# A change to a kernel

A Trainium2 kernel in raw Bass for eight cores. Each change is traced through the code before it is run; then its result is given, and at the end why.

## The inputs

From the reference program:

~~~python
D_MODEL = 1024
BATCH = 8
SEQ = 4096
DEPTH = 1
HEAD_DIM = 64
MIX_WIDTH = D_MODEL
ATT_WIDTH = MIX_WIDTH // 2
CONV_WIDTH = MIX_WIDTH - ATT_WIDTH
N_ATT_HEADS = ATT_WIDTH // HEAD_DIM
N_CONV_GROUPS = CONV_WIDTH // HEAD_DIM
N_GROUPS = N_ATT_HEADS + N_CONV_GROUPS
CONV_K = 3
D_FF = 256 * ((8 * D_MODEL // 3 + 255) // 256)
Q_BLOCK = 128
N_MOD = 9
EPS = 1e-6
IN_COLS = 3 * ATT_WIDTH + N_ATT_HEADS + 3 * CONV_WIDTH
def setup_inputs(seed: int = 0) -> dict:
    key = jax.random.key(seed)
    ks = jax.random.split(key, 20)
    f32 = jnp.float32
    D = D_MODEL
    def nrm(k, shape, fan_in):
        return jax.random.normal(k, shape, f32) * (fan_in ** -0.5)
    def gain(k, n):
        return 1.0 + 0.02 * jax.random.normal(k, (n,), f32)
    return {
        "x": jax.random.normal(ks[0], (BATCH, SEQ, D), f32),
        "c": jax.random.normal(ks[1], (BATCH, D), f32),
        "ada_w": nrm(ks[2], (D, N_MOD * D), D),
        "ada_b": 0.02 * jax.random.normal(ks[3], (N_MOD * D,), f32),
        "norm1_g": gain(ks[4], D),
        "ffn1_w_gate": nrm(ks[5], (D, D_FF), D),
        "ffn1_w_up": nrm(ks[6], (D, D_FF), D),
        "ffn1_w_down": nrm(ks[7], (D_FF, D), D_FF),
        "norm2_g": gain(ks[8], D),
        "w_in": nrm(ks[9], (D, IN_COLS), D),
        "forget_bias": 3.0 + 3.0 * jax.random.uniform(ks[10], (N_ATT_HEADS,), f32),
        "conv_w": nrm(ks[11], (CONV_K, CONV_WIDTH), CONV_K),
        "group_norm_g": gain(ks[12], MIX_WIDTH),
        "w_out": nrm(ks[13], (MIX_WIDTH, D), MIX_WIDTH),
        "norm3_g": gain(ks[14], D),
        "ffn2_w_gate": nrm(ks[15], (D, D_FF), D),
        "ffn2_w_up": nrm(ks[16], (D, D_FF), D),
        "ffn2_w_down": nrm(ks[17], (D_FF, D), D_FF),
        "final_g": gain(ks[18], D),
    }
~~~

## The kernel

This version passes the check below. Parts that the changes do not touch are left out, as marked.

~~~python
from contextlib import ExitStack
import numpy as np
import concourse.bass as bass
import concourse.mybir as mybir
from concourse.bass_utils import run_bass_kernel_spmd
F32 = mybir.dt.float32
BF16 = mybir.dt.bfloat16
AF = mybir.ActivationFunctionType
ALU = mybir.AluOpType
NB = 8
TB = 512
NFC = 22
# ... lines 13 to 20 left out
IN_UNITS = [(0, 256), (256, 256), (512, 256), (768, 256), (1024, 256), (1280, 264),
            (1544, 256), (1800, 256), (2056, 256), (2312, 256), (2568, 256), (2824, 256)]
IN_ORDER = (4, 5, 0, 1, 2, 3, 8, 10, 6, 9, 11, 7)
class Eng:
# ... lines 25 to 27 left out
    def wait_ge(self, sem, n):
        if n > self.seen.get(id(sem), 0):
            self.e.wait_ge(sem, n)
            self.seen[id(sem)] = n
# ... lines 32 to 44 left out
        before = self.until.get(b)
# ... lines 46 to 49 left out
    def tile(self, name):
        return self.banks[self.bank[name]]
WIDE = (0, 1, 2, 3, 4, 5, 6, 7)
FRING = (6, 7)
EARLY = 4
FRING4 = (2, 6, 3, 7)
def build_program():
    nc = bass.Bass("TRN2", target_bir_lowering=False)
    def din(name, shape):
# ... lines 59 to 65 stand in the diff
    w1u_d = din("w1u", [11, 128, 2048])
    w1d_d = din("w1d", [16, 128, 1536])
    win_d = din("win", [12, 128, 2112])
    wout_d = din("wout", [4, 128, 2048])
    w2g_d = din("w2g", [11, 128, 2048])
    w2u_d = din("w2u", [11, 128, 2048])
    w2d_d = din("w2d", [16, 128, 1536])
    out_d = nc.dram_tensor("outc", [NB, 128, 8 * TB], F32, kind="ExternalOutput")
# ... lines 74 to 82 left out
    hm_d = dscr("hms", [NB, 128, 8 * TB])
    with ExitStack() as st:
        base = [nc.sbuf_base + (-nc.sbuf_base) % 64]
        def at(name, off, shape, dt):
            return nc.alloc_sbuf_tensor_at(name, shape, dt, offset=off)
# ... lines 88 to 91 left out
        def sem(name):
            return st.enter_context(nc.semaphore(name))
# ... lines 94 to 96 left out
        KT = at("KT", o_arena, [128, 4, 8 * TB], BF16)
# ... lines 98 to 108 left out
        xb = [at(f"xb{k}", o_xb + 16384 * k, [128, 8, TB], F32) for k in range(2)]
        hT = at("hT", room(8192), [128, 8, TB], BF16)
        o_act = room(22528)
        actT = at("actT", o_act, [128, 12, TB], BF16)
        hF = at("hF", o_act + 12288, [128, 8, TB], BF16)
# ... lines 114 to 120 stand in the diff
        csb = at("csb", o_pt, [128, TB], F32)
        y1 = [at(f"y1{k}", o_pt + 2048 + 2048 * k, [128, TB], F32) for k in range(2)]
# ... lines 123 to 134 stand in the diff
        ident_b = at("ident_b", room(256), [128, 128], BF16)
        mean_b = at("mean_b", room(256), [128, 128], BF16)
        blk_b = at("blk_b", room(256), [128, 128], BF16)
# ... lines 138 to 142 left out
        scol = at("scol", room(32), [128, 8], F32)
# ... lines 144 to 156 left out
        sp_ = at("sp", room(128), [128, 4, 8], F32)
        hist = at("hist", room(32), [128, 4, 2], F32)
        assert base[0] <= nc.sbuf_usable_end, (base[0], nc.sbuf_usable_end)
        pbanks = [st.enter_context(nc.psum_tensor(f"pb{k}", [128, 512], F32)) for k in range(8)]
        d_w1 = [sem(f"d_w1{k}") for k in range(22)]
        d_wc1 = [sem(f"d_wc{k}") for k in range(NSLOT1)]
        d_ws1 = [sem(f"d_wsa{k}") for k in range(NSLOT1)]
        d_ws = [sem(f"d_wsb{k}") for k in range(NSLOT)]
# ... lines 165 to 177 stand in the diff
        pe_done = sem("pe_done")
        p_const, p_ones = sem("p_const"), sem("p_ones")
        a_scol, a_sq, a_ln, a_rs = sem("a_scol"), sem("a_sq"), sem("a_ln"), sem("a_rs")
        a_h1, a_h2, a_h3 = sem("a_h1"), sem("a_h2"), sem("a_h3")
        a_silu, a_th, a_csb, a_bsb, a_y1 = sem("a_silu"), sem("a_th"), sem("a_csb"), sem("a_bsb"), sem("a_y1")
        a_gsq, a_gln, a_grs, a_q, a_v = sem("a_gsq"), sem("a_gln"), sem("a_grs"), sem("a_q"), sem("a_v")
        a_gcs, a_gcl, a_gcr = sem("a_gcs"), sem("a_gcl"), sem("a_gcr")
        a_ez, a_ez2, a_f, a_p = sem("a_ez"), sem("a_ez2"), sem("a_f"), sem("a_p")
        v_ada, v_modc, v_mods = sem("v_ada"), sem("v_modc"), sem("v_mods")
# ... lines 187 to 189 left out
        v_yT, v_k, v_z, v_v, v_cum, v_g = sem("v_yT"), sem("v_k"), sem("v_z"), sem("v_v"), sem("v_cum"), sem("v_g")
        v_bias, v_po, v_out, v_f, v_gsq = sem("v_bias"), sem("v_po"), sem("v_out"), sem("v_f"), sem("v_gsq")
        G = Banks(pbanks)
# ... lines 193 to 215 left out
        def ada_at(i, t):
            if i == 0:
                return range(32 + 16 * min(t, 11) // 11, 32 + 16 * min(t + 1, 11) // 11)
            if i == 1:
                return range(48 + 32 * t // NFC, 48 + 32 * (t + 1) // NFC)
            t += NFC * (i - 3)
            return range(80 + 64 * max(0, t) // 88, min(144, 80 + 64 * max(0, t + 1) // 88))
        def later(i, t, n):
            return (i + (t + n) // NFC, (t + n) % NFC)
        HALF_AT = {}
        LOAD_AT = {}
        for i_ in range(NB):
            for t_ in range(NFC):
# ... lines 229 to 236 stand in the diff
            norm_no[name] = m
            sq_before[name] = 8 * m
        def tensor_program(e):
            pe = Eng(e)
            def open_group(name, sem, n, bank=None):
                before = G.take(name, G.next(WIDE) if bank is None else bank, sem, n)
                if before is not None:
                    pe.wait_ge(before[0], before[1])
                return G.tile(name)
            def close_group(mm, name):
                mm.then_inc(pe_done, 1)
                G.close(name)
# ... lines 249 to 253 left out
            def unit_used(name, group):
                unit_end[unit_no[name]] = G.end[group]
            def mod_half(n):
                v, hc = n // 2, n % 2
                pe.wait_ge(v_ada, 8 * n + 8)
                ps = open_group(("mod", v, hc), v_modc, n + 1)
                for f in range(4):
                    mm = e.matmul(ps[:, f:f + 1], mod_acc[n % 2][:, f * 128:(f + 1) * 128], ones_f[:, 0:1],
                                  start=True, stop=True)
                close_group(mm, ("mod", v, hc))
            def norm_stats(kind, i):
                m = norm_no[(kind, i)]
                ps = open_group((kind, i), a_ln, m + 1)
                for dc in range(8):
                    pe.wait_ge(a_sq, sq_before[(kind, i)] + dc + 1)
                    mm = e.matmul(ps[:], mean_b[:], sq[dc][:], start=(dc == 0), stop=(dc == 7))
                close_group(mm, (kind, i))
            def ffn1(i):
                for h, (f0, nf) in enumerate(FH):
                    for fc in range(f0, f0 + nf):
                        n = NFC * i + fc
                        for kind, W, sem in (("g1", W1g, a_silu), ("u1", W1u, v_act)):
                            if i == 0 and fc % 2 == 0:
                                pe.wait_ge(d_w1[fc + (kind == "u1")], 16)
                            ps = open_group((kind, i, fc), sem, n + 1)
                            for kc in range(8):
                                pe.wait_ge(a_h1, 8 * i + kc + 1)
                                mm = e.matmul(ps[:], W[:, fc, kc, :], hT[:, kc, :], start=(kc == 0), stop=(kc == 7))
# ... lines 282 to 288 left out
                    for dc in range(8):
                        m = 16 * i + 8 * h + dc
                        ps = open_group(("d1", i, h, dc), v_dn1, m + 1)
# ... lines 292 to 296 left out
                        for j in range(nf):
                            pe.wait_ge(v_act, NFC * i + f0 + j + 1)
                            mm = e.matmul(ps[:], dv[:, j, :], actT[:, j, :], start=(j == 0), stop=(j == nf - 1))
# ... lines 300 to 306 stand in the diff
            def in_proj(i):
                if i > 0:
# ... lines 309 to 311 left out
                for tt in range(4):
                    n = 4 * i + tt
                    for what, wv, nw, sem in (("v0", v0v, 256, a_v), ("v1", v1v, 264, v_v)):
                        ps = open_group((what, i, tt), sem, n + 1)
                        for kc in range(8):
                            if i == 0:
                                pe.wait_ge(a_h1, 8 * NB + kc + 1)
                            mm = e.matmul(ps[:, 0:nw], hT[:, kc, tt * 128:(tt + 1) * 128], wv[:, kc, :],
# ... lines 320 to 323 left out
                for u in range(4):
                    wname = ("in", i, u)
                    wv = unit(wname)[:, 0:2048].rearrange("p (k f) -> p k f", k=8)
                    for s_ in range(2):
                        j = 2 * (u % 2) + s_
                        ps = open_group(("qk", i, u, s_), a_q if u < 2 else v_k, 4 * i + j + 1)
                        for kc in range(8):
                            mm = e.matmul(ps[:], wv[:, kc, s_ * 128:(s_ + 1) * 128], hT[:, kc, :],
# ... lines 332 to 339 left out
                    if u == 2:
# ... lines 341 to 343 left out
                        mm = e.matmul(ps[:, 32:64], ones_f[:], sp_[:].rearrange("p a h -> p (a h)"),
                                      start=True, stop=True)
                        close_group(mm, ("cum", i))
                for cc in range(4):
                    for what, u0, sem in (("C", 8, a_csb), ("X", 10, v_u), ("B", 6, a_bsb)):
                        wname = ("in", i, u0 + cc // 2)
                        wv = unit(wname)[:, 0:2048].rearrange("p (k f) -> p k f", k=8)
                        ps = open_group((what, i, cc), sem, 4 * i + cc + 1)
                        for kc in range(8):
                            mm = e.matmul(ps[:], wv[:, kc, (cc % 2) * 128:(cc % 2 + 1) * 128], hT[:, kc, :],
# ... lines 354 to 356 left out
            def ffn2(i, rings):
                for h, (f0, nf) in enumerate(FH):
                    for j in range(nf):
                        fc = f0 + j
                        n = NFC * i + fc
                        for kind, sem in (("g2", v_sg), ("u2", v_act2)):
                            wname = (kind, i, fc // 2)
                            wv = unit(wname)[:, 0:2048].rearrange("p (k f) -> p k f", k=8)
                            ps = open_group((kind, i, fc), sem, n + 1, G.next(rings[-1]))
                            for kc in range(8):
                                pe.wait_ge(a_h3, 8 * i + kc + 1)
                                mm = e.matmul(ps[:], wv[:, kc, (fc % 2) * 128:(fc % 2 + 1) * 128], hF[:, kc, :],
# ... lines 369 to 373 left out
                    for dc in range(8):
                        wname = ("d2", i, h, dc)
                        dv = unit(wname)[:, 0:nf * 128].rearrange("p (j d) -> p j d", j=nf)
                        ps = open_group(("d2", i, h, dc), v_dn2, 16 * i + 8 * h + dc + 1, G.next(rings[-1]))
                        for j in range(nf):
                            pe.wait_ge(v_act2, NFC * i + f0 + j + 1)
                            mm = e.matmul(ps[:], dv[:, j, :], actT[:, j, :], start=(j == 0), stop=(j == nf - 1))
                            if j == nf - 1:
                                close_group(mm, ("d2", i, h, dc))
                                unit_used(wname, ("d2", i, h, dc))
                            yield ("d2", i, h, dc) if j == nf - 1 else None
# ... lines 385 to 391 stand in the diff
                    while done[0] < upto:
                        name = next(fgen)
                        done[0] += 1
                        if name is not None:
                            closed.setdefault(key, []).append(name)
                def qk(s):
                    pr, kb = steps[s]
                    dq = kb - 4 * i
# ... lines 400 to 406 stand in the diff
                        ps = open_group(("s", i, s, half), a_p, 2 * (step0(i) + s) + half + 1, 2 * t + half)
                        both.append(ps)
                    for half in range(2):
                        b0 = 64 * half
                        mm = e.matmul(both[half][:, n0:TB], KT[b0:b0 + 64, pr, kb * 128:(kb + 1) * 128],
                                      qT[b0:b0 + 64, pr, n0:TB], start=True, stop=(dq < 0))
                        if dq < 0:
                            close_group(mm, ("s", i, s, half))
                    if dq >= 0:
                        for half in range(2):
                            mm = e.matmul(both[half][:, n0:n0 + 128], ident_b[:], mask_b[:], start=False, stop=True)
                            close_group(mm, ("s", i, s, half))
                def pv(s):
                    pr, kb = steps[s]
                    n0 = max(0, kb - 4 * i) * 128
                    for half in range(2):
# ... lines 423 to 431 left out
                        mm = e.matmul(po[:, n0:TB], Vc[:, kb, pr, c0:c0 + 128], pt[(2 * s + half) % 6][:, n0:TB],
                                      start=(kb == 0), stop=(kb == nkb - 1))
                        if kb == nkb - 1:
                            close_group(mm, ("po", i, pr, half))
                def gn_att(pr):
                    if i == 0:
# ... lines 438 to 444 stand in the diff
                    mm = e.matmul(ps[:], wb_b[:], osq[1][:], start=False, stop=True)
                    close_group(mm, ("ga", i, pr))
                total = 528 - TAIL if i > 0 else 0
                if i == NB - 1:
# ... lines 449 to 458 stand in the diff
                    if s >= nkb and s % nkb == 2:
                        gn_att(s // nkb - 1)
# ... lines 461 to 466 left out
                last = len(steps)
# ... lines 468 to 470 left out
                if i > 0:
                    fill(total + TAIL, (i, last))
# ... lines 473 to 494 stand in the diff
                in_proj(i)
                rest = attention(i)
                out_proj(i)
            for n, name in enumerate(rest):
                if name is not None:
                    closed.setdefault((NB, -1), []).append(name)
                if n == 9:
                    norm_stats("n3", NB - 1)
# ... lines 503 to 507 left out
            norm_stats("nf", NB - 1)
        def scalar_program(e):
            act = Eng(e)
            def group(name):
                act.wait_ge(pe_done, G.end[name])
                return G.tile(name)
            def square(kind, i, dc):
                name = (kind, i)
# ... lines 516 to 522 stand in the diff
                    act.wait_ge(pe_done, G.end[("ga", i, 3)])
                    act.wait_ge(v_out, 8 * i + dc + 1)
                else:
                    act.wait_ge(pe_done, G.end[("ga", min(i + 1, NB - 1), 3)])
                    act.wait_ge(v_yT, 12 * min(i + 2, NB))
                    act.wait_ge(v_dn2, 16 * i + 8 + dc + 1)
                m = norm_no[name]
                if m > 0:
                    act.wait_ge(pe_done, G.end[NORMS[m - 1]])
                e.activation(sq[dc][:], xb[i % 2][:, dc, :], AF.Square).then_inc(a_sq, 1)
# ... lines 533 to 549 left out
            def h1(i):
                if i > 0:
                    act.wait_ge(pe_done, G.end[("u1", i - 1, NFC - 1)])
# ... lines 553 to 557 left out
            def h2(i, dc):
                n = 8 * (i - 1) + dc
                act.wait_ge(v_nm2, n + 1)
                if i < NB - 1:
                    dst = sq[dc][:]
                else:
# ... lines 564 to 573 stand in the diff
                    act.wait_ge(d_hm7, 16)
# ... lines 575 to 583 stand in the diff
                    ps = group(("g1", i, fc))
                    act.wait_ge(v_act, n - 2)
                    e.activation(sl[n % 3][:], ps[:], AF.Silu).then_inc(a_silu, 1)
# ... lines 587 to 589 left out
                        square("n2", i - 1, 2 * fc - 1)
                    if i > 1 and fc == 6:
                        rstd("n2", i - 1)
# ... lines 593 to 601 stand in the diff
                rstd("n1", i + 1)
                h1(i + 1)
            gcr = [nt[0], nt[1], rs[0], rs[1]]
            def gc_square(i, n):
                act.wait_ge(v_cv, 4 * i + n + 1)
                if n >= 2:
                    act.wait_ge(pe_done, G.end[("gc", i, n - 2)])
                e.activation(sq[n % 2][:], gsrc[n][:], AF.Square).then_inc(a_gcs, 1)
            def gc_ln(i, n0):
# ... lines 611 to 616 left out
                for n in range(n0, n0 + 2):
                    ps = group(("gc", i, n))
                    e.activation(gcr[n][:], ps[:], AF.Ln, bias=EPS, scale=1.0).then_inc(a_gcl, 1)
            def gc_exp(i, n0):
                for n in range(n0, n0 + 2):
                    act.wait_ge(a_gcl, 4 * i + n + 1)
                    e.activation(gcr[n][:], gcr[n][:], AF.Exp, scale=-0.5).then_inc(a_gcr, 1)
            def gn_ln(i, pr):
                k = 4 * i + pr
                ps = group(("ga", i, pr))
                act.wait_ge(v_yT, 12 * i + (4 + 2 * pr if pr > 0 else 0))
# ... lines 628 to 632 left out
            def in_proj(i):
# ... lines 634 to 659 left out
                for cc in range(4):
# ... lines 661 to 669 left out
                    act.wait_ge(v_yT, 12 * i)
# ... lines 671 to 684 left out
            def ga_square(i, pr):
# ... lines 686 to 688 left out
                if pr > 0:
                    act.wait_ge(pe_done, G.end[("ga", i, pr - 1)])
                else:
                    act.wait_ge(pe_done, G.end[("gc", i, 3)])
                e.activation(osq[0][0:65, :], osb[0][0:65, :], AF.Square).then_inc(a_gsq, 1)
                e.activation(osq[1][:], osb[1][:], AF.Square).then_inc(a_gsq, 1)
            def attention(i):
                steps = pair_steps(i)
                nkb = nkb_of(i)
                act.wait_ge(v_bias, i + 1)
                for s, (pr, kb) in enumerate(steps):
                    n0 = max(0, kb - 4 * i) * 128
# ... lines 701 to 744 left out
            e.activation(scol[:], ccol[:], AF.Silu).then_inc(a_scol, 1)
# ... lines 746 to 769 left out
        def vector_program(e):
            dve = Eng(e)
            def group(name):
# ... lines 773 to 796 stand in the diff
                ps = group(("mod", v, hc))
                c0 = v * 8 + 4 * hc
                e.tensor_tensor(modc[:, c0:c0 + 4], ps[:, 0:4], adabc[:, c0:c0 + 4], ALU.add).then_inc(v_modc, 1)
                if hc == 0:
# ... lines 801 to 814 left out
            def mod_derive(l):
                e.scalar_tensor_tensor(acol[:, l * 8:(l + 1) * 8], modc[:, (3 * l + 1) * 8:(3 * l + 2) * 8], 1.0,
                                       vecs[:, l * 8:(l + 1) * 8], ALU.add, ALU.mult).then_inc(v_mods, 1)
            def mod_gate(l):
                e.tensor_scalar(gcol[:, l * 8:(l + 1) * 8], modc[:, (3 * l + 2) * 8:(3 * l + 3) * 8],
                                (0.5, 1.0, 0.25)[l], None, ALU.mult).then_inc(v_mods, 1)
            def nm(kind, i, dc):
# ... lines 822 to 824 left out
                elif kind == "n2":
                    l, r, sem, h, n = 1, rs[1], v_nm2, a_h2, 8 * (i - 1) + dc
# ... lines 827 to 831 left out
                e.scalar_tensor_tensor(nt[dc % 2][:], xb[i % 2][:, dc, :], acol[:, l * 8 + dc:l * 8 + dc + 1],
                                       r[:], ALU.mult, ALU.mult).then_inc(sem, 1)
            def nt_free(kind, i):
                if kind == "n1":
                    dve.wait_ge(a_h1, 8 * i + 8)
                elif kind == "n2":
                    dve.wait_ge(a_h2, 8 * i)
# ... lines 839 to 845 left out
            def ffn1(i):
                for h, (f0, nf) in enumerate(FH):
                    if h == 1:
                        dve.wait_ge(pe_done, G.end[("d1", i, 0, 7)])
                    elif i > 0:
                        dve.wait_ge(pe_done, G.end[("d1", i - 1, 1, 7)])
                    for fc in range(f0, f0 + nf):
# ... lines 853 to 855 left out
                        e.tensor_tensor(actT[:, fc - f0, :], ps[:], sl[n % 3][:], ALU.mult).then_inc(v_act, 1)
# ... lines 857 to 871 left out
                    for dc in range(8):
# ... lines 873 to 875 left out
                        e.scalar_tensor_tensor(xb[i % 2][:, dc, :], ps[:], gcol[:, dc:dc + 1], xb[i % 2][:, dc, :],
                                               ALU.mult, ALU.add).then_inc(v_dn1, 1)
            gcr = [nt[0], nt[1], rs[0], rs[1]]
            def gc_scale(i, n):
                dve.wait_ge(a_gcr, 4 * i + n + 1)
                e.scalar_tensor_tensor(yT[:, 4 + n, :], gsrc[n][:], vecs[:, 36 + n:37 + n], gcr[n][:],
                                       ALU.mult, ALU.mult).then_inc(v_yT, 1)
            def final_scale(i, dc):
                dve.wait_ge(a_rs, norm_no[("nf", i)] + 1)
                e.scalar_tensor_tensor(xb[i % 2][:, dc, :], xb[i % 2][:, dc, :], vecs[:, 24 + dc:25 + dc],
                                       rs[1][:], ALU.mult, ALU.mult).then_inc(v_fx, 1)
# ... lines 887 to 1013 left out
            def attention(i):
                steps = pair_steps(i)
# ... lines 1016 to 1035 left out
            def out_proj(i):
# ... lines 1037 to 1039 left out
                for dc in range(8):
                    ps = group(("out", i, dc))
                    e.scalar_tensor_tensor(xb[i % 2][:, dc, :], ps[:], gcol[:, 8 + dc:9 + dc],
                                           xb[i % 2][:, dc, :], ALU.mult, ALU.add).then_inc(v_out, 1)
# ... lines 1044 to 1066 left out
            dve.wait_ge(v_yT, 12 * NB)
# ... lines 1068 to 1078 left out
        def sync_program(e):
            sp = Eng(e)
            def converted(source):
                c = conv_no[source]
                sp.wait_ge(d_conv[c % 8], 16 * (c // 8 + 1))
            def load_d1(i, h):
                nf = FH[h][1]
                for dc in range(8):
                    m = 16 * i + 8 * h + dc
                    sp.wait_ge(pe_done, G.end[("d1", (m - 8) // 16, (m - 8) // 8 % 2, dc)])
                    sp.wait_ge(d_s1s[dc], 16 * (h + 1))
                    e.dma_start(out=wd1[dc][:, 0:nf * 128],
                                in_=s1d[h * 8 + dc][:, 0:nf * 128]).then_inc(d_ws1[dc], 16)
            def keep_d1(h):
                nf = FH[h][1]
                for dc in range(8):
                    sp.wait_ge(d_wc1[dc], 16 * (h + 1))
                    e.dma_start(out=s1d[h * 8 + dc][:, 0:nf * 128],
                                in_=wd1[dc][:, 0:nf * 128]).then_inc(d_s1s[dc], 16)
            def load(name, src, ncol, source):
                n = unit_no[name]
                if n >= NSLOT:
                    sp.wait_ge(pe_done, unit_end[n - NSLOT])
                elif n < 4:
                    sp.wait_ge(pe_done, G.end[("d1", NB - 1, 1, min(4, (4224 * (n + 1) - 1) // 3072))])
                else:
                    sp.wait_ge(v_modc, 18)
# ... lines 1106 to 1120 stand in the diff
                if i >= 3:
                    sp.wait_ge(v_nm2, 8 * (i - 2))
                src = x_d[i] if i < NB else x1_d[0]
                e.dma_start(out=xb[i % 2][:].rearrange("p a t -> p (a t)"), in_=src).then_inc(d_x[i % 2], 16)
            def store_x1(i):
                sp.wait_ge(v_dn1, 16 * i + 16)
                e.dma_start(out=x1_d[i], in_=xb[i % 2][:].rearrange("p a t -> p (a t)")).then_inc(d_x1s[i % 2], 16)
            e.dma_start(out=vecs[:], in_=vecs_d.ap()).then_inc(d_vecs, 16)
            e.dma_start(out=ccol[:], in_=ccol_d.ap()).then_inc(d_ccol, 16)
            e.dma_start(out=adabc[:], in_=adabc_d.ap()).then_inc(d_adab, 16)
# ... lines 1131 to 1138 stand in the diff
                store_x1(i - 1)
                load_d1(i, 0)
                load_x(i + 1)
                load_d1(i, 1)
            for name in sorted(unit_no, key=unit_no.get):
# ... lines 1144 to 1157 left out
        def gpsimd_program(e):
            gp = Eng(e)
            count = [0]
            def const(op):
                op.then_inc(p_const, 1)
                count[0] += 1
                gp.wait_ge(p_const, count[0])
            def load_w1(u):
                src = w1g_d if u % 2 == 0 else w1u_d
                W = W1g if u % 2 == 0 else W1u
                k = u // 2
                e.dma_start(out=W[:, 2 * k:2 * k + 2, :, :].rearrange("p a k f -> p (a k f)"),
# ... lines 1170 to 1177 stand in the diff
            const(e.memset(ident_b[:], 0.0))
            const(e.affine_select(ident_b[:], ident_b[:], [[-1, 128]], ALU.not_equal, 1.0,
                                  base=0, channel_multiplier=1))
# ... lines 1181 to 1196 left out
            def cast_d1(h):
                nf = FH[h][1]
                for dc in range(8):
                    if h == 1:
                        gp.wait_ge(pe_done, G.end[("d1", 0, 0, dc)])
                        gp.wait_ge(d_s1s[dc], 16)
                    elif dc >= 5:
                        gp.wait_ge(v_ada, 32)
                    e.dma_start(out=wd1[dc][:, 0:nf * 128],
                                in_=w1d_d[h * 8 + dc][:, 0:nf * 128]).then_inc(d_wc1[dc], 16)
            def conv(name, out_ap, in_ap):
                c = conv_no[name] = len(conv_no)
                if c >= 8:
                    gp.wait_ge(d_conv[c % 8], 16 * (c // 8))
                e.dma_start(out=out_ap, in_=in_ap).then_inc(d_conv[c % 8], 16)
            todo = [(("in", u), sin[u][:, 0:8 * IN_UNITS[u][1]], win_d[u][:, 0:8 * IN_UNITS[u][1]]) for u in IN_ORDER]
            todo += [(("o", u), sout[u], wout_d[u]) for u in range(4)]
            for h, (f0, nf) in enumerate(FH):
                for u in range(f0 // 2, (f0 + nf) // 2):
# ... lines 1216 to 1238 stand in the diff
            def load_x1(i):
                if i == 1:
                    gp.wait_ge(d_x1s[1], 16 * (NB // 2))
                    gp.wait_ge(v_nm2, 8 * (NB - 1))
                else:
                    gp.wait_ge(d_out[i % 2], 16 * (i // 2))
                e.dma_start(out=xb[i % 2][:].rearrange("p a t -> p (a t)"), in_=x1_d[i]).then_inc(d_x1l[i % 2], 16)
            def store_out(i):
                gp.wait_ge(v_fx, 8 * i + 8)
                e.dma_start(out=out_d[i], in_=xb[i % 2][:].rearrange("p a t -> p (a t)")).then_inc(d_out[i % 2], 16)
            gp.wait_ge(a_h2, 8 * (NB - 1))
            e.dma_start(out=hm_d[NB - 1], in_=h7[:].rearrange("p a t -> p (a t)")).then_inc(d_hm7, 16)
# ... lines 1251 to 1258 left out
            for dc in range(8):
                gp.wait_ge(v_fx, 8 * (NB - 1) + dc + 1)
                e.dma_start(out=out_d[NB - 1][:, dc * TB:(dc + 1) * TB], in_=xb[(NB - 1) % 2][:, dc, :]).then_inc(d_out[1], 16)
            gp.wait_ge(d_out[0], 16 * (NB // 2))
            gp.wait_ge(d_out[1], 16 * (NB // 2 - 1 + 8))
# ... lines 1264 to 1280 left out
        for dc in range(8):
# ... lines 1282 to 1284 left out
def kernel(x, c, ada_w, ada_b, norm1_g, ffn1_w_gate, ffn1_w_up, ffn1_w_down,
# ... lines 1286 to 1299 left out
    vecs[:, 52:60] = np.broadcast_to(f32(forget_bias)[None, :], (128, 8))
    win = np.zeros((12, 128, 2112), np.float32)
# ... lines 1302 to 1308 stand in the diff
        "w2g": np.stack([_units(f32(ffn2_w_gate), u * 256, 256) for u in range(11)]),
        "w2u": np.stack([_units(f32(ffn2_w_up), u * 256, 256) for u in range(11)]),
# ... lines 1311 to 1313 left out
    for b in range(8):
        m = dict(shared)
        m["xc"] = np.ascontiguousarray(x[b].reshape(8, 512, 8, 128).transpose(0, 3, 2, 1).reshape(8, 128, 4096))
# ... lines 1317 to 1324 left out
~~~

## The check

Each version is built for the chip and then run in the instruction-level simulator with its race detector on. The run must end, and the outputs must be finite and agree with the reference within bounds. A version can fail by a data race, a semaphore race, a deadlock, NaN or inf, wrong values, a read of memory that it has not written, or a refusal by the build. The simulator fills memory that was never written with NaN and refuses most reads of bytes that still belong to an earlier tile.

## Change 1, to the kernel above

~~~diff
--- before.py
+++ after.py
@@ -59,7 +59,7 @@
         return nc.dram_tensor(name, shape, F32, kind="ExternalInput")
     x_d = din("xc", [NB, 128, 8 * TB])
     ccol_d = din("ccol", [128, 8])
-    ada_d = din("ada", [9, 2, 8, 128, 512])
+    ada_d = din("ada", [9, 2, 4, 128, 1024])
     vecs_d = din("vecs", [128, 60])
     adabc_d = din("adabc", [128, 72])
     w1g_d = din("w1g", [11, 128, 2048])
@@ -114,7 +114,7 @@
         gnr = at("gnr", o_act + 20480, [128, TB], F32)
         h7 = at("h7", o_act, [128, 8, TB], BF16)
         wd1 += [at(f"wd1{5 + k}", o_act + 12288 + 3072 * k, [128, 1536], BF16) for k in range(3)]
-        ada_early = [at(f"ada_early{k}", o_act + 2048 * k, [128, 512], F32) for k in range(10)]
+        ada_early = [at(f"ada_early{k}", o_act + 4096 * k, [128, 1024], F32) for k in range(5)]
         o_pt = room(6144)
         pt = [at(f"pt{k}", o_pt + 1024 * k, [128, TB], BF16) for k in range(6)]
         sl = [at(f"sl{k}", o_pt + 3072 + 1024 * k, [128, TB], BF16) for k in range(3)]
@@ -123,12 +123,13 @@
         o_osb = room(4096)
         osb = [at(f"osb{k}", o_osb + 2048 * k, [128, TB], F32) for k in range(2)]
         o_sq = room(4096)
+        sq4 = [at(f"sq4{k}", (o_sq, o_osb)[k], [128, 4 * TB], BF16) for k in range(2)]
         sq = [at(f"sq{k}", (o_sq if k < 4 else o_osb) + 1024 * (k % 4), [128, TB], BF16) for k in range(8)]
         nt = [at(f"nt{k}", room(2048), [128, TB], F32) for k in range(2)]
         osq = [at(f"osq{k}", o_sq + 1024 * k, [128, TB], BF16) for k in range(2)]
         o_gsrc = room(8192)
         gsrc = [at(f"gsrc{k}", o_gsrc + 2048 * k, [128, TB], F32) for k in range(4)]
-        ada_late = [at(f"ada_late{k}", o_gsrc + 2048 * k, [128, 512], F32) for k in range(4)]
+        ada_late = [at(f"ada_late{k}", o_gsrc + 4096 * k, [128, 1024], F32) for k in range(2)]
         rs = [at(f"rs{k}", room(2048), [128, TB], F32) for k in range(2)]
         ones_f = at("ones_f", room(512), [128, 128], F32)
         tri_f = at("tri_f", room(512), [128, 128], F32)
@@ -165,13 +166,13 @@
         d_s1s = [sem(f"d_s1s{k}") for k in range(NSLOT1)]
         d_conv = [sem(f"d_conv{k}") for k in range(8)]
         d_vecs, d_ccol, d_adab = sem("d_vecs"), sem("d_ccol"), sem("d_adab")
-        d_ada = [sem(f"d_ada{k}") for k in range(10)]
-        d_adl = [sem(f"d_adl{k}") for k in range(4)]
-        d_adg = [sem(f"d_adg{k}") for k in range(4)]
+        d_ada = [sem(f"d_ada{k}") for k in range(5)]
+        d_adl = [sem(f"d_adl{k}") for k in range(2)]
+        d_adg = [sem(f"d_adg{k}") for k in range(2)]
         d_x = [sem(f"d_x{k}") for k in range(2)]
         d_x1s = [sem(f"d_x1s{k}") for k in range(2)]
         d_x1l = [sem(f"d_x1l{k}") for k in range(2)]
-        d_hms = [sem(f"d_hms{k}") for k in range(8)]
+        d_hms = [sem(f"d_hms{k}") for k in range(2)]
         d_hm7 = sem("d_hm7")
         d_hml = sem("d_hml")
         d_out = [sem(f"d_out{k}") for k in range(2)]
@@ -229,8 +230,11 @@
                 for k_ in ada_at(i_, t_):
                     if k_ % 8 == 7:
                         HALF_AT[later(i_, t_, 2 if i_ > 0 else 1)] = k_ // 8
-                    if 48 <= k_ + 4 < 144:
-                        LOAD_AT.setdefault(later(i_, t_, 1), []).append(k_ + 4)
+                    if k_ % 2 == 1 and 24 <= k_ // 2 + 2 < 72:
+                        LOAD_AT.setdefault(later(i_, t_, 1), []).append(k_ // 2 + 2)
+        KORDER = (4, 5, 6, 7, 0, 1, 2, 3)
+        YT_AT = [6, 8, 10, 12, 1, 2, 3, 4]
+        NLATE = 7
         NORMS = norms_in_order()
         sq_before = {}
         for m, name in enumerate(NORMS):
@@ -300,7 +304,7 @@
                         close_group(mm, ("d1", i, h, dc))
             def gn_conv(i, n):
                 pe.wait_ge(a_gcs, 4 * i + n + 1)
-                ps = open_group(("gc", i, n), a_gcl, 4 * i + n + 1, n % 2 if i <= EARLY else 2 * (n % 2))
+                ps = open_group(("gc", i, n), a_gcl, 4 * i + n + 1, n % 2 if 1 <= i <= EARLY else 2 * (n % 2))
                 mm = e.matmul(ps[:], blk_b[:], sq[n % 2][:], start=True, stop=True)
                 close_group(mm, ("gc", i, n))
             tile_no = [0]
@@ -385,7 +389,7 @@
             def attention(i):
                 steps = pair_steps(i)
                 nkb = nkb_of(i)
-                rings = [FRING4 if i <= EARLY else FRING]
+                rings = [FRING4 if 1 <= i <= EARLY else FRING]
                 fgen = ffn2(i - 1, rings) if i > 0 else iter(())
                 done = [0]
                 def fill(upto, key):
@@ -400,7 +404,7 @@
                     n0 = max(0, dq) * 128
                     pe.wait_ge(a_q, 4 * i + pr + 1)
                     pe.wait_ge(v_k, 4 * (kb // 4) + pr + 1)
-                    t = tile_no[0] % 2 if i > EARLY else 0
+                    t = 0 if 1 <= i <= EARLY else tile_no[0] % 2
                     tile_no[0] += 1
                     both = []
                     for half in range(2):
@@ -438,7 +442,7 @@
                         pe.wait_ge(v_gsq, 2 * pr + 2)
                     else:
                         pe.wait_ge(a_gsq, 8 * (i - 1) + 2 * pr + 2)
-                    t = tile_no[0] % 2 if i > EARLY else 0
+                    t = 0 if 1 <= i <= EARLY else tile_no[0] % 2
                     tile_no[0] += 1
                     ps = open_group(("ga", i, pr), a_gln, 4 * i + pr + 1, 2 * t)
                     e.matmul(ps[:], wa_b[0:65, :], osq[0][0:65, :], start=True, stop=False)
@@ -449,10 +453,10 @@
                     total = 528 - TAIL - REST
                 qk(0)
                 for s in range(len(steps)):
-                    if s + 1 < len(steps) and i > EARLY:
+                    if s + 1 < len(steps) and not 1 <= i <= EARLY:
                         qk(s + 1)
                     fill(total * (2 * s + 1) // (2 * len(steps)), (i, s))
-                    if s + 1 < len(steps) and i <= EARLY:
+                    if s + 1 < len(steps) and 1 <= i <= EARLY:
                         qk(s + 1)
                     pv(s)
                     fill(total * (2 * s + 2) // (2 * len(steps)), (i, s))
@@ -473,22 +477,31 @@
                 rings.append(WIDE)
                 return fgen
             def out_proj(i):
-                for dc in range(8):
+                def part(dc, n0, n1):
                     wname = ("o", i, dc // 2)
                     wv = unit(wname)[:, 0:2048].rearrange("p (k f) -> p k f", k=8)
-                    ps = open_group(("out", i, dc), v_out, 8 * i + dc + 1)
-                    for n_, kc in enumerate((4, 5, 6, 7, 0, 1, 2, 3)):
-                        pe.wait_ge(v_yT, 12 * i + (kc - 3 if kc >= 4 else 4 + 2 * kc + 2))
+                    if n0 == 0:
+                        open_group(("out", i, dc), v_out, 8 * i + dc + 1)
+                    ps = G.tile(("out", i, dc))
+                    for n_ in range(n0, n1):
+                        kc = KORDER[n_]
+                        pe.wait_ge(v_yT, 12 * i + YT_AT[kc])
                         mm = e.matmul(ps[:], wv[:, kc, (dc % 2) * 128:(dc % 2 + 1) * 128], yT[:, kc, :],
                                       start=(n_ == 0), stop=(n_ == 7))
-                    close_group(mm, ("out", i, dc))
-                    unit_used(wname, ("out", i, dc))
+                    if n1 == 8:
+                        close_group(mm, ("out", i, dc))
+                        unit_used(wname, ("out", i, dc))
+                for dc in range(8):
+                    if dc == 0:
+                        for d in range(4):
+                            part(d, 0, NLATE)
+                    part(dc, NLATE if dc < 4 else 0, 8)
                     if dc == 2 and 0 < i < NB - 1:
                         norm_stats("nf", i - 1)
             pe.wait_ge(p_const, N_CONST)
+            norm_stats("n1", 0)
             for n in range(4):
                 mod_half(n)
-            norm_stats("n1", 0)
             for i in range(NB):
                 ffn1(i)
             for i in range(NB):
@@ -516,7 +529,7 @@
                 if kind == "n1":
                     act.wait_ge(d_x[i % 2], 16 * (i // 2 + 1))
                     if i >= 3:
-                        act.wait_ge(d_hms[dc], 16 * (i - 2))
+                        act.wait_ge(d_hms[dc // 4], 16 * (i - 2))
                 elif kind == "n2":
                     act.wait_ge(v_dn1, 16 * i + 8 + dc + 1)
                 elif kind == "n3":
@@ -564,10 +577,6 @@
                     dst = h7[:, dc, :]
                 e.activation(dst, nt[dc % 2][:], AF.Identity, bias=modc[:, 24 + dc:25 + dc],
                              scale=1.0).then_inc(a_h2, 1)
-            def store_h2(i, dc):
-                n = 8 * (i - 1) + dc
-                act.wait_ge(a_h2, n + 1)
-                e.dma_start(out=hm_d[i][:, dc * TB:(dc + 1) * TB], in_=sq[dc][:]).then_inc(d_hms[dc], 16)
             def h3(i, dc):
                 act.wait_ge(v_nm3, 8 * i + dc + 1)
                 if i == 0 and dc == 0:
@@ -575,9 +584,9 @@
                 e.activation(hF[:, dc, :], nt[dc % 2][:], AF.Identity, bias=modc[:, 48 + dc:49 + dc],
                              scale=1.0).then_inc(a_h3, 1)
             def load_rows(i, t):
-                for k in LOAD_AT.get((i, t), ()):
-                    act.wait_ge(v_ada, k - 3)
-                    e.dma_start(out=ada_late[k % 4][:], in_=ada_d[k // 16, k // 8 % 2, k % 8]).then_inc(d_adg[k % 4], 16)
+                for p in LOAD_AT.get((i, t), ()):
+                    act.wait_ge(v_ada, 2 * p - 2)
+                    e.dma_start(out=ada_late[p % 2][:], in_=ada_d[p // 8, p // 4 % 2, p % 4]).then_inc(d_adg[p % 2], 16)
             def ffn1(i):
                 for fc in range(NFC):
                     n = NFC * i + fc
@@ -593,9 +602,6 @@
                     if i > 1 and 7 <= fc <= 10:
                         h2(i - 1, 2 * fc - 14)
                         h2(i - 1, 2 * fc - 13)
-                    if i > 1 and 8 <= fc <= 11:
-                        store_h2(i - 1, 2 * fc - 16)
-                        store_h2(i - 1, 2 * fc - 15)
                     if 16 <= fc <= 19:
                         square("n1", i + 1, 2 * fc - 32)
                         square("n1", i + 1, 2 * fc - 31)
@@ -773,24 +779,24 @@
                 dve.wait_ge(pe_done, G.end[name])
                 return G.tile(name)
             def ada_row(k):
-                n, kc = k // 8, k % 8
+                n, kc, p = k // 8, k % 8, k // 2
                 acc = mod_acc[n % 2]
-                if k < 32:
-                    dve.wait_ge(d_ada[k % 10], 16 * (k // 10 + 1))
-                    aw = ada_early[k % 10]
+                if p < 16:
+                    dve.wait_ge(d_ada[p % 5], 16 * (p // 5 + 1))
+                    aw = ada_early[p % 5][:, 512 * (k % 2):512 * (k % 2) + 512]
                 else:
-                    if k < 48:
-                        dve.wait_ge(d_adl[k % 4], 16 * (k // 4 - 7))
+                    if p < 24:
+                        dve.wait_ge(d_adl[p % 2], 16 * (p // 2 - 7))
                     else:
-                        dve.wait_ge(d_adg[k % 4], 16 * (k // 4 - 11))
-                    aw = ada_late[k % 4]
+                        dve.wait_ge(d_adg[p % 2], 16 * (p // 2 - 11))
+                    aw = ada_late[p % 2][:, 512 * (k % 2):512 * (k % 2) + 512]
                 if kc == 0:
                     if n >= 2:
                         dve.wait_ge(pe_done, G.end[("mod", (n - 2) // 2, n % 2)])
-                    e.tensor_scalar(acc[:], aw[:], scol[:, kc:kc + 1], None, ALU.mult).then_inc(v_ada, 1)
+                    e.tensor_scalar(acc[:], aw, scol[:, kc:kc + 1], None, ALU.mult).then_inc(v_ada, 1)
                 else:
                     dve.wait_ge(v_ada, k)
-                    e.scalar_tensor_tensor(acc[:], aw[:], scol[:, kc:kc + 1], acc[:],
+                    e.scalar_tensor_tensor(acc[:], aw, scol[:, kc:kc + 1], acc[:],
                                            ALU.mult, ALU.add).then_inc(v_ada, 1)
             def mod_half(n):
                 v, hc = n // 2, n % 2
@@ -1106,15 +1112,14 @@
                 converted(source)
                 e.dma_start(out=wsl[n % NSLOT][:, 0:ncol], in_=src).then_inc(d_ws[n % NSLOT], 16)
             def load_ada(v):
-                for k in range(16 * v, 16 * v + 16):
+                for p in range(8 * v, 8 * v + 8):
                     if v < 2:
-                        if k >= 10:
-                            sp.wait_ge(v_ada, k - 9)
-                        e.dma_start(out=ada_early[k % 10][:], in_=ada_d[v, k // 8 % 2, k % 8]).then_inc(d_ada[k % 10], 16)
+                        if p >= 5:
+                            sp.wait_ge(v_ada, 2 * p - 8)
+                        e.dma_start(out=ada_early[p % 5][:], in_=ada_d[v, p // 4 % 2, p % 4]).then_inc(d_ada[p % 5], 16)
                     else:
-                        if k >= 36:
-                            sp.wait_ge(v_ada, k - 3)
-                        e.dma_start(out=ada_late[k % 4][:], in_=ada_d[v, k // 8 % 2, k % 8]).then_inc(d_adl[k % 4], 16)
+                        sp.wait_ge(v_ada, max(32, 2 * p - 2))
+                        e.dma_start(out=ada_late[p % 2][:], in_=ada_d[v, p // 4 % 2, p % 4]).then_inc(d_adl[p % 2], 16)
             def load_x(i):
                 if i >= 2:
                     sp.wait_ge(d_x1s[i % 2], 16 * (i // 2))
@@ -1131,8 +1136,8 @@
             load_x(0)
             load_ada(0)
             load_ada(1)
+            load_ada(2)
             load_x(1)
-            load_ada(2)
             keep_d1(0)
             keep_d1(1)
             for i in range(1, NB):
@@ -1170,8 +1175,6 @@
                             in_=src[k]).then_inc(d_w1[u], 16)
             const(e.memset(ones_f[:], 1.0))
             const(e.memset(mean_b[:], 1.0 / 1024.0))
-            load_w1(0)
-            load_w1(1)
             const(e.memset(tri_f[:], 1.0))
             const(e.affine_select(tri_f[:], tri_f[:], [[1, 128]], ALU.is_ge, 0.0,
                                   base=0, channel_multiplier=-1))
@@ -1216,23 +1219,33 @@
                     todo += [(("g2", u), s2g[u], w2g_d[u]), (("u2", u), s2u[u], w2u_d[u])]
                 for k in range(8 * h, 8 * h + 8):
                     todo.append((("d2", k), s2d[k][:, 0:nf * 128], w2d_d[k][:, 0:nf * 128]))
-            for u in range(2, 12):
+            gp.wait_ge(v_ada, 28)
+            for u in range(12):
                 load_w1(u)
             cast_d1(0)
             for u in range(12, 22):
                 load_w1(u)
             cast_d1(1)
+            def store_h2(i, hc):
+                gp.wait_ge(a_h2, 8 * (i - 1) + 4 * hc + 4)
+                e.dma_start(out=hm_d[i][:, 4 * hc * TB:4 * (hc + 1) * TB], in_=sq4[hc][:]).then_inc(d_hms[hc], 16)
+            stored = 1
             for c, (name, out_ap, in_ap) in enumerate(todo):
-                t = 3 * NFC + 86 * c // len(todo)
+                t = 2 * NFC + 128 * c // len(todo)
+                while stored < NB - 1 and t >= NFC * (stored + 1) + 9:
+                    store_h2(stored, 0)
+                    store_h2(stored, 1)
+                    stored += 1
                 gp.wait_ge(pe_done, G.end[("u1", t // NFC, t % NFC)])
                 conv(name, out_ap, in_ap)
+            assert stored == NB - 1
             gp.wait_ge(pe_done, G.end[("u1", NB - 1, NFC - 1)])
             e.memset(Vc[:, :, :, 64:66], 1.0).then_inc(p_ones, 1)
             def load_h(i):
                 gp.wait_ge(pe_done, G.end[("B", i - 1, 3)])
                 if i < NB - 1:
-                    for dc in range(8):
-                        gp.wait_ge(d_hms[dc], 16 * i)
+                    for hc in range(2):
+                        gp.wait_ge(d_hms[hc], 16 * i)
                 else:
                     gp.wait_ge(d_hm7, 16)
                 e.dma_start(out=hT[:].rearrange("p a t -> p (a t)"), in_=hm_d[i]).then_inc(d_hml, 16)
@@ -1302,7 +1315,8 @@
     for u, (c0, ncol) in enumerate(IN_UNITS):
         win[u, :, 0:8 * ncol] = _units(f32(w_in), c0, ncol)
     shared = {
-        "ada": np.ascontiguousarray(f32(ada_w).reshape(8, 128, 9, 2, 512).transpose(2, 3, 0, 1, 4)),
+        "ada": np.ascontiguousarray(f32(ada_w).reshape(4, 2, 128, 9, 2, 512)
+                                    .transpose(3, 4, 0, 2, 1, 5).reshape(9, 2, 4, 128, 1024)),
         "adabc": _col(ada_b), "vecs": vecs,
         "w1g": _ffn_resident(f32(ffn1_w_gate)), "w1u": _ffn_resident(f32(ffn1_w_up)), "w1d": _down(f32(ffn1_w_down)),
         "win": win, "wout": np.stack([_units(f32(w_out), u * 256, 256) for u in range(4)]),
~~~

### Trace

1. The hunks, in order.
- `ada_d` becomes [9,2,4,128,1024], with two row blocks per transfer.
- `ada_early` becomes 5 x 4096 B and `ada_late` 2 x 4096 B. `sq4` is two [128,2048] BF16 views over `o_sq` and `o_osb`.
- `d_ada` 10→5, `d_adl` and `d_adg` 4→2, `d_hms` 8→2.
- `LOAD_AT` now holds pair numbers; `KORDER`, `YT_AT` and `NLATE` are new.
- For i=0, `gn_conv`, the score tiles, `ga` and the ring take the late-block PSUM banks.
- `out_proj` runs seven products of dc 0..3 ahead. The first `norm_stats` moves before `mod_half`.
- `square` waits `d_hms[dc // 4]`; `store_h2` leaves the ACT queue for gpsimd.
- `ada_row`, `load_ada` and `load_rows` use pairs; `load_ada(2)` moves before `load_x(1)`.
- All `load_w1` wait `v_ada` 28; the conversion schedule changes; the host repacks `ada`.

2. Host packing. `reshape(4, 2, 128, 9, 2, 512)` gives row = 256a + 128b + partition and column = 1024v + 512hc + j. `transpose(3, 4, 0, 2, 1, 5)` gives [v, hc, a, partition, b, j]. Row block k%8 = 2(p%4)+(k%2) is therefore in half k%2 of pair p = k//2, which is what `[:, 512 * (k % 2):512 * (k % 2) + 512]` reads. The indices `p // 8`, `p // 4 % 2`, `p % 4` agree. `aw` is already an access pattern, and the uses drop `[:]`.

3. Space. 5 x 4096 = 20480 B equals 10 x 2048; 2 x 4096 equals 4 x 2048. `sq4` adds no room and each view is exactly 4096 B. `wd1[5..7]` start at 12288 in `o_act`, over `ada_early3` and `ada_early4`; `elif dc >= 5: gp.wait_ge(v_ada, 32)` still covers the last early row.

4. Early pair semaphores. p=5 waits `v_ada` 2, so rows 0 and 1 are consumed. p=15 waits 22, so rows 20 and 21 (pair 10, slot 0) are consumed. The DVE waits 16*(p//5+1): 16 for p=4, 32 for p=5, 64 for p=15 as the fourth use of slot 0. A slot's next transfer follows consumption of its previous one, so no two are in flight on one semaphore.

5. Late pairs. p=16 and 17 wait 32; p=18 waits 34 (rows 32, 33); p=23 waits 44 (rows 42, 43). The DVE counts p//2-7 run 1 to 4. For `d_adg`, p//2-11 runs from 1 at p=24 to 24 at p=71, and 48 pairs over two slots make 24 each.

6. Does `LOAD_AT` starve the DVE? Row 45 is in `ada_at(0, 9)` = range(45,46), so pair 24 is loaded at (0,10), waiting `v_ada` 46. Row 47 is at t=10, so pair 25 is loaded at (0,11). Row 48 is first used at (1,0). In i=1, 32 rows spread over 22 tiles, at most 3 rows in two adjacent tiles. Pair p goes out one tile after row 2p-3, and row 2p comes at least two tiles after that row. Thus the DVE at tile t+2 needs ACT only through tile t+1, and that load needs only the DVE row at t. Later blocks are sparser. The exact place of `load_rows` inside a tile is left out; the one-tile lag leaves no cycle in the printed lines.

7. Start-up order. PE now runs `norm_stats("n1", 0)` first, needing `a_sq`, whose squares need `d_x[0]`; `load_x(0)` precedes `load_ada(0)`. Rows 8 and up wait for mod group 0, now behind those statistics. Could that close a cycle? The printed `scol` activation precedes the squares, and `square` for i=0 waits only for x. The ACT lines after `scol` are left out; the printed ones show no return edge. Gpsimd finishes the constants before waiting `v_ada` 28, and rows 0..27 need SP, ACT, PE and constants but no W1. No cycle.

8. `load_ada(2)` before `load_x(1)`. Its last wait is `v_ada` 44. Row 43 falls in `ada_at(0, 8)` = range(43,45), in the first half of ffn1(0), which needs W1 units and x0 but nothing of `load_x(1)`. `load_x(1)` then serves squares at fc 16, and `keep_d1(0)` comes before `cast_d1(1)` must have `d_s1s`. The down group of half 0 needs only `cast_d1(0)`. It progresses.

9. `store_h2` on gpsimd. The DMA waits `a_h2` 8(i-1)+4hc+4, so four whole ACT writes are complete and bytes of `sq[4hc..4hc+3]` are in place. The overwriter is `square("n1", i+1)`, which waits `d_hms[dc // 4]` at 16(i-1): with i=2, 16, the store of block 1. Both transfers use separate semaphores. The next store on one needs h2 of the next block, which follows those squares, so only one is in flight per semaphore. `load_h` asks 16*i on both, i up to 6; stores 1..6 give 96. Destination columns 4*hc*TB to 4*(hc+1)*TB match.

10. Can gpsimd stall between a conversion and a store? `todo` has 12+4+22+16 = 54 entries. t = 44 + 128c//54: c=4 gives 53 = 22*2+9, so store 1 goes there; the previous conversion waited t=51, u1(2,7). For store 6, c=50 gives 162 and c=51 gives 164 ≥ 163, so the last wait before it is u1(7,8). h2 runs at fc 7..10 and the blocked squares at fc 16, so every wait before a store concerns work ahead of those squares. c=53 gives 169, a real tile, and `stored` ends at 7, satisfying the assertion. The earlier casts wait on block 0 only.

11. Block 0 banks. Scores now use 0,1 then 2,3; `ga` uses 0 or 2; `gn_conv` uses 0 and 2. `fgen` is empty at i=0, so the ring is not drawn from, and `fill` does nothing. Since `total` is 0, moving `qk(s + 1)` before `fill` leaves PE order as it was. Example: qk(s+1) takes one tile and `ga` the other, whose occupant was score s; its exponentials were needed by pv(s), already issued. The next qk reuses the tile of score s+1, released by `a_p`. Every change of bank goes through `open_group`, whose wait uses the previous holder's semaphore, and consumers fetch by name. The `po` bank choice is left out, but the i > EARLY blocks use this same layout alongside it.

12. `out_proj`. `YT_AT` gives 6,8,10,12 for kc 0..3 and 1..4 for kc 4..7, equal to the old expression. For dc 0..3, n_ 0..6 need at most count 10, and kc=3 needs 12. Are four open accumulations safe? They are opened consecutively from the eight-bank WIDE ring; the body of `G.next` is left out, but the ring must rotate over distinct banks for successive groups. The Trainium skill's PSUM page says a starting matmul clears bits over its own 2 KiB bank only, so separate banks keep each partial sum. `start` is at n_=0 and `stop` at n_=7 across both parts. The `nf` group opens while dc 3 is open, a fifth turn of the ring.

13. Does opening early block? Previous holders are attention, ffn2 or, in block 0, `in_proj` groups, released by ACT or DVE work that needs no output group. Units o0 and o1 are now held together; each load waits for the unit NSLOT earlier, and the branch for n ≥ 4 shows NSLOT exceeds 4. Closing order stays dc 0..7, so `G.end` and `unit_end` stay ordered.

14. Weighing. No count, slot or bank failed. The riskiest new access is gpsimd's DMA read of `sq4`, closed by `gp.wait_ge(a_h2, 8 * (i - 1) + 4 * hc + 4)` and by `act.wait_ge(d_hms[dc // 4], 16 * (i - 2))`. What remains is the unseen bank picker and the ACT start-up lines. The forecast is a pass.

Verdict before the run: it passes the check (chance of passing: 84 in 100).

### Result

The version read memory that it had not written, or went out of bounds.

~~~text
RuntimeError: Attempt to read data for sbuf tensor sq40_96 (id: 59) accessed memory that's potentially conflicting with
  - sq0_98 (line 87, 
~~~

## Trying a fix

The message names a read of SBUF tensor `sq40_96`, refused because its bytes conflict with `sq0_98`; the rest is cut. `sq40` is `sq4[0]`, `sq0` is `sq[0]`, both at `o_sq`; likely 96 and 98 number the tensors, and 59 is the id of `sq40`. The ACT activations, `h2` among them, write through `sq[dc]`, so the bytes belong to `sq0` to `sq3`. Then `store_h2` on gpsimd reads them with `in_=sq4[hc][:]`, a tensor that nothing ever wrote. Trace step 9 checks the semaphore and the bytes, which hold, but not which tensor owns them. The added `sq4` allocation and its read set this off; `sq41` over `sq4` to `sq7` has the same slip. Writer and reader must share one allocation. Slicing `sq` from `sq4` supplies that for both halves at every use, and keeps the two wide stores and their counts.

~~~diff
--- before.py
+++ after.py
@@ -125,5 +125,5 @@
         o_sq = room(4096)
         sq4 = [at(f"sq4{k}", (o_sq, o_osb)[k], [128, 4 * TB], BF16) for k in range(2)]
-        sq = [at(f"sq{k}", (o_sq if k < 4 else o_osb) + 1024 * (k % 4), [128, TB], BF16) for k in range(8)]
+        sq = [sq4[k // 4][:, (k % 4) * TB:(k % 4 + 1) * TB] for k in range(8)]
         nt = [at(f"nt{k}", room(2048), [128, TB], F32) for k in range(2)]
         osq = [at(f"osq{k}", o_sq + 1024 * k, [128, TB], BF16) for k in range(2)]
~~~

Slice k starts 1024 * (k % 4) bytes into its half, so every address, wait and space total stays. The wide store now reads the tensor that the four activations wrote. The new risks are that the uses `sq[dc][:]` now index an access pattern instead of a tensor, and that `osq` and `osb` still alias parts of the halves, though the squares are rewritten before each use. The run stopped early enough to hide a later fault. These weigh less than the cure. Chance of passing: 82 in 100.

The patched version passed the check.

The check passed, so `sq4` can be read once `sq` is cut from it, and slices of an access pattern serve at every use of `sq[dc][:]`. Addresses, waits and both stores, of 4096 bytes a partition, are as before: the program does the same, and the patch only gives the bytes one owner and quiets the check. Nothing of the change is given up. The patched version was not run on a chip. No other place in the printed lines needs mending.

## Why change 1 failed

The rule comes from the stated check: most reads of bytes that still belong to another tile are refused, whatever semaphores order the access. Before the change, `in_=sq[dc][:]` read each chunk under the name that ACT had written.

The bytes themselves were sound: `gp.wait_ge(a_h2, 8 * (i - 1) + 4 * hc + 4)` covers the four chunk writes. On the printed lines a chip would move the right data, since an address carries no tensor name; only the checker objects.

The trace in hindsight. Step 9 fell short. It held, truly, that "four whole ACT writes are complete and bytes of `sq[4hc..4hc+3]` are in place", and so tested order and addresses only. Step 3 had noted that `sq4` "adds no room" and passed on. Setting `dst = sq[dc][:]` beside `in_=sq4[hc][:]`, with no write to `sq4` anywhere in the diff, would have shown the fault. Step 14 even ranked this read as the riskiest and called it closed by two semaphore waits, which do not bear on ownership.

Two counts hold on recounting, and the patched version leaves them as they were. Step 10 says "the last wait before it is u1(7,8)", and c=50 does give t=162, which is tile 8 of block 7; the entry at c=51, where store 6 is issued, waits only after the store. Step 6 says pair p goes out one tile after row 2p-3; `k_ // 2 + 2` at odd k gives that.

To carry over. When a change reads bytes through a new tensor laid over existing ones, as here to merge several transfers, check that the bytes read under the new name were also written under it, or cut the narrow views from the wide tensor; a semaphore that orders the accesses does not satisfy this simulator's ownership check.
